# A change to a kernel

A Trainium2 kernel in Tile. Each change is traced through the code before it is run; then its result is given, and at the end why.

## The inputs

From the reference program:

~~~python
D_MODEL = 1024
BATCH = 1
SEQ = 1024
DEPTH = 1
DEC_BATCH = 8
DEC_SEQ = 1
PAST_LEN = 2048
PAGE_SIZE = 128
WINDOWS = (128, 512, 2048)
DILATIONS = (1, 4, 16)
N_GROUPS = 3
H_G = 8
DH_A = 64
A_GROUP = H_G * DH_A
A_QKV = N_GROUPS * A_GROUP
Q_BLOCK = 128
NH_B = 4
DK_B = 256
B_WIDTH = NH_B * DK_B
CONV_B = 4
MLSTM_CHUNK = 64
D_FF = 2816
CONV_F = 3
NUM_BUCKETS = 32
MAX_DISTANCE = 2048
RMS_EPS = 1e-6
IN_SIZES = (A_QKV, A_QKV, A_QKV, B_WIDTH, B_WIDTH, B_WIDTH, B_WIDTH, NH_B, NH_B, D_MODEL, D_MODEL)
IN_COLS = 3 * A_QKV + 4 * B_WIDTH + 2 * NH_B + 2 * D_MODEL
kernel_name = 'dilated_attn_mlstm_gated_hybrid_step'
_drawn_inputs = setup_inputs
def setup_inputs(seed: int = 0) -> dict:
    key = jax.random.key(seed)
    ks = jax.random.split(key, 32)
    f32 = jnp.float32
    def nrm(i, shape, scale):
        return scale * jax.random.normal(ks[i], shape, f32)
    lens = [min(w, PAST_LEN) for w in WINDOWS]
    i_bias = nrm(20, (DEPTH, NH_B), 0.1)
    f_bias = jnp.linspace(3.0, 6.0, NH_B, dtype=f32)[None, :] + nrm(21, (DEPTH, NH_B), 0.1)
    return {
        'x_prompt': nrm(0, (BATCH, SEQ, D_MODEL), 1.0),
        'x_sample': nrm(1, (DEC_BATCH, DEC_SEQ, D_MODEL), 1.0),
        'cache_kv_w128': nrm(2, (DEPTH, DEC_BATCH, lens[0], 2, H_G, DH_A), 1.0),
        'cache_kv_w512': nrm(3, (DEPTH, DEC_BATCH, lens[1], 2, H_G, DH_A), 1.0),
        'cache_kv_w2048': nrm(4, (DEPTH, DEC_BATCH, lens[2], 2, H_G, DH_A), 1.0),
        'state_mlstm_conv': nrm(5, (DEPTH, DEC_BATCH, CONV_B - 1, 2 * B_WIDTH), 1.0),
        'state_mlstm_C': nrm(6, (DEPTH, DEC_BATCH, NH_B, DK_B, DK_B), 0.1),
        'state_mlstm_n': nrm(7, (DEPTH, DEC_BATCH, NH_B, DK_B), 0.1),
        'state_mlstm_m': nrm(8, (DEPTH, DEC_BATCH, NH_B), 1.0),
        'state_ffn_conv': nrm(9, (DEPTH, DEC_BATCH, CONV_F - 1, 2 * D_FF), 1.0),
        'rel_bias': nrm(10, (NUM_BUCKETS, N_GROUPS * H_G), 0.2),
        'norm1_g': 1.0 + nrm(11, (DEPTH, D_MODEL), 0.02),
        'w_in': nrm(12, (DEPTH, D_MODEL, IN_COLS), D_MODEL ** -0.5),
        'mconv_w': nrm(13, (DEPTH, CONV_B, 2 * B_WIDTH), CONV_B ** -0.5),
        'mconv_b': nrm(14, (DEPTH, 2 * B_WIDTH), 0.02),
        'mgate_b': jnp.stack([i_bias, f_bias], axis=1),
        'w_pa': nrm(15, (DEPTH, A_GROUP, D_MODEL), A_GROUP ** -0.5),
        'w_pb': nrm(16, (DEPTH, B_WIDTH, D_MODEL), B_WIDTH ** -0.5),
        'w_o': nrm(17, (DEPTH, D_MODEL, D_MODEL), D_MODEL ** -0.5),
        'norm2_g': 1.0 + nrm(18, (DEPTH, D_MODEL), 0.02),
        'w_up': nrm(19, (DEPTH, D_MODEL, 2 * D_FF), D_MODEL ** -0.5),
        'fconv_w': nrm(22, (DEPTH, CONV_F, 2 * D_FF), CONV_F ** -0.5),
        'fconv_b': nrm(23, (DEPTH, 2 * D_FF), 0.02),
        'w_down': nrm(24, (DEPTH, D_FF, D_MODEL), D_FF ** -0.5),
        'final_norm_g': 1.0 + nrm(25, (D_MODEL,), 0.02),
    }
def setup_inputs(seed=0):
    import zlib
    import numpy as np
    out = dict(_drawn_inputs(seed))
    spreads = {}
    factors = {'rel_bias': 3.809, 'norm2_g': 2.885, 'fconv_b': 3.689, 'final_norm_g': 2.805}
    for name, (base, spread) in spreads.items():
        noise = np.random.default_rng([zlib.crc32(name.encode()), seed]).standard_normal(out[name].shape)
        drawn = base * np.exp(spread * noise) if base else spread * noise
        out[name] = jnp.asarray(drawn.astype(out[name].dtype))
    for name, factor in factors.items():
        out[name] = (out[name] * factor).astype(out[name].dtype)
    return out
~~~

## The kernel

This version passes the check below. Parts that the changes do not touch are left out, as marked.

~~~python
from contextlib import ExitStack
import math
import concourse.bass as bass
import concourse.tile as tile
from concourse import mybir
from concourse._compat import with_exitstack
F32 = mybir.dt.float32
F32R = mybir.dt.float32r
ACTF = mybir.ActivationFunctionType
ALU = mybir.AluOpType
AX = mybir.AxisListType
S = 1024
NB = 8
T = S + NB
DM = 1024
# ... lines 16 to 21 left out
CQB, CKB, CVB, COB, CIF, CGA, CGB = 4608, 5632, 6656, 7680, 8704, 8712, 9736
DFF = 2816
NFF = DFF // 128
# ... lines 25 to 41 left out
):
# ... lines 43 to 48 left out
    dram = ctx.enter_context(tc.tile_pool(name="dram", bufs=1, space=bass.MemoryType.DRAM))
    const = ctx.enter_context(tc.tile_pool(name="const", bufs=1))
# ... lines 51 to 53 left out
    c2 = ap_stack.enter_context(tc.tile_pool(name="c2", bufs=1, reuse_waits="tile"))
    ap_ = ap_stack.enter_context(tc.tile_pool(name="ap", bufs=NA, reuse_waits="tile"))
    class Phase:
# ... lines 57 to 59 left out
        def next(self):
            self.close()
            self.stack = ExitStack()
            self.pool = self.stack.enter_context(tc.tile_pool(name=f"wk{self.n}", bufs=3, reuse_waits="tile"))
            self.n += 1
# ... lines 65 to 68 left out
        def tile(self, *a, **k):
            return self.pool.tile(*a, **k)
    wk = Phase()
    wk.next()
    pp = ctx.enter_context(tc.tile_pool(name="pp", bufs=3, space=bass.MemoryType.PSUM))
    px = ctx.enter_context(tc.tile_pool(name="px", bufs=5, space=bass.MemoryType.PSUM))
    def A(name, cols=T, dt=F32):
        return ap_.tile([128, cols], dt, tag="A", name=name)
# ... lines 77 to 79 left out
    def X(name):
        return px.tile([128, 512], F32, tag="x", name=name)
    def dma_w(out, in_):
        nc.sync.dma_start(out=out, in_=in_)
    def dma_in(out, in_):
        nc.gpsimd.dma_start(out=out, in_=in_)
    def dma_out(out, in_):
        nc.gpsimd.dma_start(out=out, in_=in_)
    in_order = tc.keep_in_program_order
    vec_d = dram.tile([24, 384], F32, name="vec_d")
    rep_d = [dram.tile([n, 128, 384], F32, name=f"rep_d{i}") for i, n in enumerate((2, 6, 8, 8))]
    gate_d = dram.tile([8, S], F32, name="gate_d")
    gates_d = dram.tile([8, NB], F32, name="gates_d")
    mprow_d = dram.tile([32, 2], F32, name="mprow_d")
    mprev_d = dram.tile([4, 8], F32, name="mprev_d")
    mx_d = dram.tile([32, 128], F32, name="mx_d")
    dec_d = dram.tile([32, 1], F32, name="dec_d")
    scs_d = dram.tile([32, 3], F32, name="scs_d")
    ss = const.tile([128, 16], F32, name="ss")
    ident = const.tile([128, 128], F32, name="ident")
    maskT = c2.tile([128, 128], F32, name="maskT")
# ... lines 101 to 103 left out
    def load_x(i):
        xn[i] = A(f"xn{i}")
# ... lines 106 to 111 left out
    gbc = A("gbc")
    dma_w(gbc[:, 0:DM], _bcast(norm1_g, 0, [[0, 128], [1, DM]]))
    dma_w(ident, cst[:, 0:128])
# ... lines 115 to 131 left out
    def split_w(raw, k, m, pin=False):
        if pin and pin == "A":
            hi, lo = A("whi", 1024, F32R), A("wlo", 1024, F32R)
# ... lines 135 to 140 left out
    def split(raw, hi, lo, n, pin=False):
        a = nc.scalar.copy(hi[:, 0:n], raw[:, 0:n])
        b = nc.vector.tensor_tensor(out=lo[:, 0:n], in0=raw[:, 0:n], in1=hi[:, 0:n].bitcast(F32), op=ALU.subtract)
        if pin:
            in_order(a)
            in_order(b)
# ... lines 147 to 159 left out
        ps = X("ppx") if wide and ci else pp.tile([128, 512], F32, tag="pp", name="pp")
# ... lines 161 to 166 left out
    junk = [A("junk0"), A("junk1")]
    hT = acts_kt
    o = in_order
    rst = [wk.tile([128, 4], F32, tag="rst", name="rst", bufs=9) for _ in range(9)]
# ... lines 171 to 186 left out
    def norm1_c(i):
# ... lines 188 to 190 left out
        for k0 in (0, 4):
            ps = X("pxt")
            for k in range(4):
                nc.tensor.transpose(ps[:, k * 128:k * 128 + n], xn[i][0:n, (k0 + k) * 128:(k0 + k + 1) * 128], ident[0:n, 0:n])
            pv = ps.rearrange("p (k t) -> p k t", t=128)[:, :, 0:n]
            hi, lo = act_hi[:, k0:k0 + 4, t0:t0 + n], act_lo[:, k0:k0 + 4, t0:t0 + n]
            o(nc.scalar.copy(hi, pv))
            parts.append((lo, pv, hi))
        return parts
    def norm1_d(parts):
        for lo, pv, hi in parts:
            o(nc.vector.tensor_tensor(out=lo, in0=pv, in1=hi.bitcast(F32), op=ALU.subtract))
# ... lines 203 to 205 left out
    raws.append(raw_w(w_in2[:, AQ:AQ + 128]))
    raws.append(raw_w(w_in2[:, 2 * AQ:2 * AQ + 128]))
# ... lines 208 to 210 left out
    rb = c2.tile([33, 24], F32, name="rb")
    dma_w(rb[0:32, :], rel_bias)
    nc.vector.memset(rb[32:33, :], 1.0)
    ohA = [A("oh"), A("oh")]
# ... lines 215 to 218 left out
    for i in range(9):
# ... lines 220 to 225 left out
        if i in (1, 2, 3):
            first_w.append(split_w(*raws[len(first_w)], pin="A" if i == 3 else True))
    e4 = const.tile([128, 32], F32, name="e4")
    nc.vector.tensor_reduce(out=e4, in_=ident.rearrange("p (c i) -> p i c", c=4), axis=AX.X, op=ALU.add)
# ... lines 230 to 232 left out
    nc.tensor.transpose(pg[:, 0:8], g2row, ident[0:8, 0:8])
    gT = const.tile([128, 8], F32, name="gT")
    nc.vector.tensor_copy(gT, pg[:, 0:8])
    wk.next()
    def wt(shape, name):
        return wk.tile(shape, F32, tag=name, name=name, bufs=1)
    for g in range(3):
        oh = ohA[g // 2][0:33, (g % 2) * 384:(g % 2 + 1) * 384]
        pv = X("pv")
        nc.tensor.matmul(pv[0:8, 0:384], rb[:, g * 8:(g + 1) * 8], oh, start=True, stop=True)
        if g % 2 == 0:
            vecs = A("vec")
        vec = vecs[0:8, (g % 2) * 384:(g % 2 + 1) * 384]
        nc.vector.tensor_copy(vec, pv[0:8, 0:384])
# ... lines 247 to 253 left out
    nc.vector.tensor_copy(rbx, rb.rearrange("k (i h) -> k i h", h=2).unsqueeze(2).to_broadcast([33, 12, 8, 2]))
    pz = wt([128, 3, 256], "pz")
    nc.gpsimd.memset(pz, 0.0)
    qk16 = wt([128, 3, 8, 2], "qk16")
    nc.gpsimd.memset(qk16, 0.0)
    pd = wt([16, 3, 32], "pd")
    nc.gpsimd.memset(pd, 0.0)
    smp = wt([128, 4, 3, 3, 8], "smp")
    stn_d = [dram.tile([S, 12], F32, name=f"stn_d{p}") for p in range(4)]
# ... lines 263 to 268 stand in the diff
    class Unit:
        def __init__(self, pair, g, st):
            self.pair, self.g, self.st = pair, g, st
        def steps(self):
            pair, g = self.pair, self.g
            d = DIL[g]
            self.qkv = [A("qT"), A("kT"), A("vT")]
            evacs = []
            for kind, dst in enumerate(self.qkv):
                def evac(ci, t0, n, ps, kind=kind, dst=dst):
                    npm = min(n, S - t0)
                    if g == 0:
                        dv, sv = dst[:, t0:t0 + npm], ps[:, 0:npm]
                    else:
                        dv = dst[:, 0:S].rearrange("p (r u) -> p r u", r=d)[:, :, t0 // d:(t0 + npm) // d]
                        sv = ps[:, 0:npm].rearrange("p (u r) -> p r u", r=d)
                    if kind == 0:
                        nc.scalar.mul(dv, sv, -0.125)
                    elif kind == 1:
                        nc.scalar.copy(dv, sv)
                    else:
                        nc.vector.tensor_copy(dv, sv)
                    if npm < n:
                        if kind == 0:
                            nc.vector.tensor_scalar(out=smp[:, pair, kind, g, :], in0=ps[:, npm:n], scalar1=-0.125, scalar2=None, op0=ALU.mult)
                        else:
                            nc.vector.tensor_copy(smp[:, pair, kind, g, :], ps[:, npm:n])
                evacs.append(evac)
            if pair == 0 and g == 0:
                for ci in range(len(CHUNKS)):
                    for k in range(3):
                        proj_chunk(first_w[k], hT, evacs[k], ci)
                        yield
            else:
                for kind, evac in enumerate(evacs):
                    col = kind * AQ + g * 512 + pair * 128
                    w = load_w(w_in2[:, col:col + 128])
                    for ci in range(len(CHUNKS)):
                        proj_chunk(w, hT, evac, ci)
                        yield
            attn_tiles(self)
        def slots(self):
            return attn_slots(self)
    def attn_tiles(un):
        pair, g = un.pair, un.g
        qT, kT, vT = un.qkv
        vn = A("vn")
        kn = A("kn")
        keep = ((7,), (1, 3, 5, 7), tuple(range(8)))[g]
        for src, dst, blks in ((vT, vn, tuple(range(8))), (kT, kn, keep)):
            for b0 in range(0, len(blks), 4):
                bl = blks[b0:b0 + 4]
                pt = X("ptr")
                for i, b in enumerate(bl):
                    nc.tensor.transpose(pt[:, i * 128:(i + 1) * 128], src[:, b * 128:(b + 1) * 128], ident)
# ... lines 324 to 331 left out
                else:
                    nc.scalar.copy(dv, sv)
        for kv, src in ((0, kn), (1, vn)):
# ... lines 335 to 337 left out
            elif g == 1:
# ... lines 339 to 344 left out
        for hd in range(2):
            gh = g * 8 + pair * 2 + hd
# ... lines 347 to 354 left out
            bias.append(bt)
        un.vn, un.bias = vn, bias
    def attn_slots(un):
# ... lines 358 to 364 stand in the diff
            prev = (g == 0 and b > 0) or (g == 1 and b % 2 == 1)
            nk = 2 if prev else 1
            return nk, b - (nk - 1)
        G = 4 if g == 2 else 2
        groups = [range(b, b + G) for b in range(0, 8, G)]
        def chained(ms):
            for m in ms:
                in_order(m)
        def stage_s(bs):
            ss_ = [X("s"), X("s")]
            at, c = {}, 0
            for b in bs:
                at[b] = c
                c += span(b)[0] * 128
            def matmuls():
                for b in bs:
                    nk, k0 = span(b)
                    kw = nk * 128
                    for hd in range(2):
                        pr = slice(hd * 64, (hd + 1) * 64)
                        yield nc.tensor.matmul(ss_[hd][:, at[b]:at[b] + kw], qT[pr, b * 128:(b + 1) * 128], kT[pr, k0 * 128:k0 * 128 + kw], start=True, stop=True)
            chained(matmuls())
            for b in bs:
                kw = span(b)[0] * 128
                for hd in range(2):
                    sb = wk.tile([128, 256], F32, tag="sb", name="sb", bufs=8)
                    cm = (g * 8 + b) * 4 + hd
                    cl = (g * 8 + b) * 4 + 2 + hd
                    nc.vector.tensor_tensor_reduce(
                        out=sb[:, 0:kw], in0=ss_[hd][:, at[b]:at[b] + kw], in1=bias[hd][:, 256 - kw:256], scale=1.0, scalar=3e38,
                        op0=ALU.add, op1=ALU.min, accum_out=st[:, cm:cm + 1],
                    )
                    nc.scalar.activation(out=sb[:, 0:kw], in_=sb[:, 0:kw], func=ACTF.Exp, scale=-1.0, bias=st[:, cm:cm + 1], accum_out=st[:, cl:cl + 1])
                    live[(b, hd)] = sb
        def stage_t(bs):
            work = [(b, hd, i) for b in bs for hd in range(2) for i in range(span(b)[0])]
            banks = [work[i:i + 4] for i in range(0, len(work), 4)]
            pts = {}
            def matmuls():
                for bank in reversed(banks):
                    pt = X("pt")
                    for x, (b, hd, i) in reversed(list(enumerate(bank))):
                        yield nc.tensor.transpose(pt[:, x * 128:(x + 1) * 128], live[(b, hd)][:, i * 128:(i + 1) * 128], ident)
# ... lines 408 to 413 left out
            for b in bs:
                for hd in range(2):
                    live.pop((b, hd))
            live[bs] = pts
        def stage_v(bs):
            pts = live.pop(bs)
            def matmuls():
                for b in bs:
# ... lines 422 to 426 left out
                    for i in range(nk):
                        kb = k0 + i
                        for hd in range(2):
                            pr = slice(hd * 64, (hd + 1) * 64)
                            yield nc.tensor.matmul(
                                po[pr, bi * 128:(bi + 1) * 128], vn[:, kb * 128 + hd * 64:kb * 128 + hd * 64 + 64],
                                pts[(b, hd, i)], start=(i == 0), stop=(i == nk - 1),
                            )
            chained(matmuls())
            for b in bs:
# ... lines 437 to 440 left out
                if g == 0:
                    nc.any.tensor_copy(oT[:, half * 512:(half + 1) * 512], po)
                else:
                    hr = d // 2
                    dv = oT[:, 0:S].rearrange("p (u r) -> p r u", r=d)[:, half * hr:(half + 1) * hr, :]
                    nc.any.tensor_copy(dv, po.rearrange("p (r u) -> p r u", r=hr))
        n = len(groups)
        for x in range(n + 2):
            if x < n:
                stage_s(groups[x])
            if 0 <= x - 2 < n:
# ... lines 452 to 457 stand in the diff
            sv = st[:, g * 32:(g + 1) * 32].rearrange("p (b k) -> p b k", k=4)
            if g == 0:
                dma_out(_bcast(stn_d[pair][:, :], 0, [[12, 128], [1536, 8], [1, 4]]), sv)
            elif g == 1:
# ... lines 462 to 464 left out
                for q in range(2):
                    dma_out(_bcast(stn_d[pair][:, :], q * 12 + 8, [[192, 64], [24, 8], [1, 4]]), sv[q * 64:(q + 1) * 64])
    def combine_b(pair):
# ... lines 468 to 473 stand in the diff
        in_order(tt(out=M, in0=nm[0], in1=nm[1], op=ALU.min))
        tt(out=M, in0=M, in1=nm[2], op=ALU.min)
        e = [fw[:, 2 + g] for g in range(3)]
# ... lines 477 to 482 stand in the diff
        tt(out=den, in0=el[0], in1=el[1], op=ALU.add)
        tt(out=den, in0=den, in1=el[2], op=ALU.add)
        nc.vector.reciprocal(den, den)
# ... lines 486 to 533 stand in the diff
        sb = wk.tile([16, 387], F32, tag="ssb", name="ssb", bufs=1)
        nc.scalar.copy(sb, pb[0:16, 0:387])
# ... lines 536 to 565 stand in the diff
        for g in range(3):
            vt = vts[g]
# ... lines 568 to 577 stand in the diff
        for hd in range(2):
# ... lines 579 to 584 stand in the diff
    def gates_proj():
        dma_w(maskT, cst[:, 128:256])
        gsb = A("gsb")
        gb_sb = c2.tile([8, 1], F32, name="gb_sb")
# ... lines 589 to 594 left out
    def gates_log():
        ig = G("ig")
        fx = G("fx")
        for dst, r0 in ((ig, 0), (fx, 4)):
            dma_in(dst[:, 0:128], gate_d[r0:r0 + 4, :].rearrange("h (c t) -> (h c) t", t=128))
            dma_in(dst[:, 128:129], gates_d[r0:r0 + 4, :].rearrange("h (b u) -> (h b) u", u=1))
        lf = G("lf")
# ... lines 602 to 609 stand in the diff
        nc.vector.tensor_tensor(out=gb, in0=ga, in1=ga, op=ALU.mult)
        nc.vector.tensor_scalar(out=gc, in0=gb, scalar1=1.0 / 17.0, scalar2=1.0 / 15.0, op0=ALU.mult, op1=ALU.add)
# ... lines 612 to 617 stand in the diff
        def scan(src, op, name):
            cur = src
            for i, d in enumerate((1, 2, 4, 8, 16, 32, 64)):
                nxt = G(f"{name}{i}")
# ... lines 622 to 650 stand in the diff
        nc.vector.tensor_copy(rows[:, 0:128], aa[:, 0:128])
        nc.scalar.activation(out=rows[:, 128:256], in_=mxx[:, 0:128], func=ACTF.Exp, scale=-1.0, bias=mprev)
        nmxl = c2.tile([32, 1], F32, name="nmxl")
        nc.vector.tensor_scalar(out=nmxl, in0=mxx[:, 127:128], scalar1=-1.0, scalar2=None, op0=ALU.mult)
        nc.scalar.activation(out=rows[:, 256:384], in_=aa[:, 0:128], func=ACTF.Exp, bias=nmxl)
        emt = G("emt")
        nc.vector.tensor_tensor(out=emt[:, 0:128], in0=bcum[:, 0:128], in1=mxx[:, 0:128], op=ALU.add)
        nc.scalar.activation(out=rows[:, 384:512], in_=emt[:, 0:128], func=ACTF.Exp, scale=-1.0)
        decr = c2.tile([32, 1], F32, name="decr")
        nc.scalar.activation(out=decr, in_=mprev, func=ACTF.Exp, bias=nmxl)
        dma_out(dec_d[:, :], decr)
# ... lines 662 to 670 stand in the diff
        nc.vector.tensor_scalar(out=scs[:, 5:6], in0=scs[:, 4:5], scalar1=-1.0, scalar2=None, op0=ALU.mult)
        nc.scalar.activation(out=scs[:, 0:1], in_=scs[:, 3:4], func=ACTF.Exp, bias=scs[:, 5:6])
        nc.scalar.activation(out=scs[:, 1:2], in_=ig[:, 128:129], func=ACTF.Exp, bias=scs[:, 5:6])
        nc.scalar.activation(out=scs[:, 2:3], in_=scs[:, 5:6], func=ACTF.Exp)
        for h in range(4):
# ... lines 676 to 681 stand in the diff
        dma_in(decb, _bcast(dec_d[:, :], 0, [[0, 128], [1, 32]]))
        sc8 = c2.tile([8, 4, 3], F32, name="sc8")
        dma_in(sc8, scs_d[:, :].rearrange("(h b) k -> b h k", b=8))
        scb = c2.tile([128, 96], F32, name="scb")
        dma_in(scb, _bcast(scs_d[:, :], 0, [[0, 128], [1, 96]]))
        scb3 = scb.rearrange("p (h b k) -> p h b k", b=8, k=3)
        pcx = X("pcx")
        for i in range(4):
            nc.tensor.transpose(pcx[:, i * 32:(i + 1) * 32], rows[:, i * 128:(i + 1) * 128], ident[0:32, 0:32])
        gcol = c2.tile([128, 128], F32, name="gcol")
        nc.vector.tensor_copy(gcol, pcx[:, 0:128])
        return gcol, decb, sc8, scb3
    tga_d = dram.tile([DM, T], F32, name="tga_d")
    tgb_d = dram.tile([512, T], F32, name="tgb_d")
# ... lines 696 to 699 left out
    def gate_steps(dst_d, col0, js):
        for j in js:
            tg = A("tga")
            def evac(ci, t0, n, ps, tg=tg):
                nc.scalar.activation(out=tg[:, t0:t0 + n], in_=ps[:, 0:n], func=ACTF.Tanh, scale=0.5)
            w = load_w(w_in2[:, col0 + j * 128:col0 + (j + 1) * 128])
            for ci in range(len(CHUNKS)):
                proj_chunk(w, hT, evac, ci)
                yield
            dma_out(dst_d[j * 128:(j + 1) * 128, :], tg[:, 0:T])
    def gate_a(j):
        tg = A("tga")
        gate(tg, CGA + j * 128)
        dma_out(tga_d[j * 128:(j + 1) * 128, :], tg[:, 0:T])
    def gate_b(j):
        tg = A("tgb0")
        gate(tg, CGB + j * 128)
        dma_out(tgb_d[j * 128:(j + 1) * 128, :], tg[:, 0:T])
    def rows_load(srcs, alloc):
        tiles, c = [], 128
        for src in srcs:
            n, at = src.shape[0], 0
            while at < n:
                if c == 128:
                    tiles.append([alloc(), 0])
                    c = 0
                step = min(n - at, 128 - c)
                dma_w(tiles[-1][0][c:c + step, :], src[at:at + step, :])
                c += step
                at += step
                tiles[-1][1] = c
        return tiles
    def rows_T(tiles, out):
        p0 = 0
        for t, cnt in tiles:
            ps = X("prow")
            in_order(nc.tensor.transpose(ps[:, 0:cnt], t[0:cnt, :], ident[0:cnt, 0:cnt]))
            nc.scalar.copy(out[:, p0:p0 + cnt], ps[:, 0:cnt])
            p0 += cnt
# ... lines 739 to 794 stand in the diff
        pair, g = divmod(stage, 3)
        if g == 0:
            st = sts[pair] if pair < 2 else wk.tile([128, 96], F32, tag="st", name="st", bufs=2)
        units.append(Unit(pair, g, st))
    for _ in units[0].steps():
        pass
    gates_proj()
    for stage in range(12):
# ... lines 803 to 826 stand in the diff
                dma_out(kvs[g][0].rearrange("b o k h c -> b (o k) (h c)")[:, kv, pair * 128:(pair + 1) * 128], sn_d[pair][(kv + 1) * 24 + g * 8:(kv + 1) * 24 + g * 8 + 8, :])
    wk.next()
    ut = c2.tile([128, 11, 16], F32, name="ut")
    qm = c2.tile([128, 2, 256], F32, name="qm")
# ... lines 831 to 833 left out
    def conv_in(j, col, scl):
        u = A("u", UW)
# ... lines 836 to 838 left out
        def evac(ci, t0, n, ps):
            npm = min(n, S - t0)
            nc.scalar.copy(u[:, 3 + t0:3 + t0 + npm], ps[:, 0:npm])
            if npm < n:
                nc.scalar.copy(sv[:, :, 3], ps[:, npm:n])
# ... lines 844 to 846 left out
        z = A("z", ZW)
# ... lines 848 to 850 left out
        th = A("th", ZW)
# ... lines 852 to 854 left out
    class Head:
        def __init__(self, h):
            self.h = h
            self.q, self.k, self.o = [None, None], [None, None], [None, None]
            self.vt = [None, None]
            self.va = {}
            self.C = [None, None]
            self.kw, self.P, self.num = {}, {}, {}
            self.new = wk.tile([128, 4, 2, 8], F32, tag="new", name="new", bufs=2)
            self.steps = [
                lambda: self.qk(1, 0), lambda: self.qk(1, 1), lambda: self.qk(0, 0), lambda: self.qk(0, 1),
                lambda: self.v(0), lambda: self.v(1), lambda: self.ogate(0), lambda: self.ogate(1),
            ]
# ... lines 868 to 873 left out
        def ogate(self, f):
            o = A("tO")
# ... lines 876 to 881 left out
        def v(self, f):
            vt = A("vTm")
            def evac(ci, t0, n, ps):
                nc.scalar.copy(vt[:, t0:t0 + n], ps[:, 0:n])
# ... lines 886 to 889 left out
        def weights(self):
            WT = A("WT")
            dma_in(WT[:, 0:S], _bcast(mx_d[:, :], self.h * 1024, [[0, 128], [1, 1024]]))
            w3 = WT[:, 0:S].rearrange("p (c t) -> p c t", t=128)
            nc.vector.tensor_tensor(out=w3, in0=w3, in1=maskT.unsqueeze(1).to_broadcast([128, 8, 128]), op=ALU.add)
# ... lines 895 to 898 left out
        def stage_a(self, c):
            i = self.h * 8 + c
            cs = slice(c * 128, (c + 1) * 128)
            pk = X("pkm")
            for f in range(2):
                nc.tensor.transpose(pk[:, f * 128:(f + 1) * 128], self.k[f][:, cs], ident)
            for f in range(2):
                nc.tensor.transpose(pk[:, 256 + f * 128:256 + (f + 1) * 128], self.vt[f][:, cs], ident)
# ... lines 907 to 913 left out
            for f in range(2):
                nc.tensor.matmul(s[:, 0:128], self.k[f][:, cs], self.q[f][:, cs], start=(f == 0), stop=(f == 1))
# ... lines 916 to 918 left out
        def stage_b(self, c):
            i = self.h * 8 + c
            cs = slice(c * 128, (c + 1) * 128)
            va, kw, P = self.va.pop(c), self.kw.pop(c), self.P.pop(c)
            num = wk.tile([128, 257], F32, tag="num", name="num", bufs=2)
            if c:
                ni = X("ni")
                for f in range(2):
                    nc.tensor.matmul(ni[:, 0:257], self.q[f][:, cs], self.C[f], start=(f == 0), stop=(f == 1))
# ... lines 928 to 949 left out
        def stage_c(self, c):
            cs = slice(c * 128, (c + 1) * 128)
            hn = self.num.pop(c)
            ph = X("ph")
            bt = wk.tile([128, 2, 128], F32, tag="bt", name="bt", bufs=2)
            for f in range(2):
                nc.tensor.transpose(ph[:, f * 128:(f + 1) * 128], hn[:, f * 128:(f + 1) * 128], ident)
            for f in range(2):
                nc.vector.scalar_tensor_tensor(out=bt[:, f, :], in0=self.o[f][:, cs], scalar=1.0, in1=ph[:, f * 128:(f + 1) * 128], op0=ALU.add, op1=ALU.mult)
            dma_out(bT_d[self.h * 256:(self.h + 1) * 256, cs].rearrange("(f p) t -> p f t", p=128), bt)
# ... lines 960 to 980 left out
        def new_tokens(self, stage):
# ... lines 982 to 985 left out
            if stage == 0:
                self.nat = []
                for w in range(3):
                    ps = X("pnat")
                    t = t8(f"nat{w}")
                    for f in range(2):
                        nc.tensor.transpose(ps[0:8, f * 128:(f + 1) * 128], new[:, w, f, :], ident)
                    nc.vector.tensor_copy(t, ps[0:8, 0:256])
                    self.nat.append(t)
# ... lines 995 to 998 left out
                self.vms = dram.tile([8, 256], F32, name=f"vms{h}")
# ... lines 1000 to 1003 left out
            if stage == 1:
# ... lines 1005 to 1020 left out
            if stage == 1:
                self.c0 += [self.load_state(b) for b in range(4, NB)]
            if stage in (1, 2):
                self.vb = A("vb", 1024)
                dma_in(self.vb, _bcast(self.vms[:, :], (stage - 1) * 1024, [[0, 128], [1, 1024]]))
                for b in range(4 * (stage - 1), 4 * stage):
# ... lines 1027 to 1036 left out
            if stage == 3:
                c8, v8 = self.c8, self.nat[2]
                nc.vector.tensor_scalar(out=v8, in0=v8, scalar1=c8[:, 2:3], scalar2=None, op0=ALU.mult)
                ns = wk.tile([128, 256], F32, tag="kw", name="ns", bufs=2)
# ... lines 1041 to 1060 left out
        after = Head(h + 1) if h < 3 else None
# ... lines 1062 to 1066 left out
        ps = X("put")
# ... lines 1068 to 1086 left out
    xp = ctx.enter_context(tc.tile_pool(name="xp", bufs=8, reuse_waits="tile"))
    wk.next()
    def M16(name, dt=F32):
        return wk.tile([128, T], dt, tag="M16", name=name, bufs=16)
    def R(name):
        return wk.tile([128, T], F32, tag="R", name=name, bufs=2)
# ... lines 1093 to 1104 left out
    for j in range(KT):
        mg.append(xp.tile([128, T], F32, tag="x1", name="mg"))
# ... lines 1107 to 1115 left out
        def evac_a(ci, t0, n, ps, tg=mg[j]):
# ... lines 1117 to 1120 left out
        def evac_b(ci, t0, n, ps, tg=tgb[j], m=mg[j]):
# ... lines 1122 to 1135 left out
    ps = X("pxs")
# ... lines 1137 to 1155 left out
        def evac_o(ci, t0, n, ps, j=j, xt=xt, xj=xj, finish=finish):
# ... lines 1157 to 1190 left out
        ps = X("prb")
# ... lines 1192 to 1198 left out
        return wk.tile([128, cols], dt, tag="A3", name=name, bufs=NF)
# ... lines 1200 to 1276 left out
        ps = pp.tile([128, 512], F32, tag="pp", name="ppd") if banks[0] % 2 else X("ppd")
# ... lines 1278 to 1299 left out
    steps = [(j, half) for j in range(NFF) for half in range(2)]
# ... lines 1301 to 1351 left out
def kernel(**inputs):
# ... lines 1353 to 1359 left out
    for name in _INS:
        a = _np.ascontiguousarray(inputs[name])
        arrays[f"in_{name}_dram"] = a
        args.append(nc.dram_tensor(f"in_{name}_dram", a.shape, _mybir.dt.from_np(a.dtype), kind="ExternalInput").ap())
    for name, a in zip(("cst", "oneh"), _constants()):
        arrays[f"in_{name}_dram"] = a
        args.append(nc.dram_tensor(f"in_{name}_dram", a.shape, F32, kind="ExternalInput").ap())
    for i, shape in enumerate(_OUTS):
        args.append(nc.dram_tensor(f"out_{i}_dram", shape, F32, kind="ExternalOutput").ap())
# ... lines 1369 to 1372 left out
~~~

## The check

Each version is built for the chip and then run in the instruction-level simulator with its race detector on. The run must end, and the outputs must be finite and agree with the reference within bounds. A version can fail by a data race, a semaphore race, a deadlock, NaN or inf, wrong values, a read of memory that it has not written, or a refusal by the build. The simulator fills memory that was never written with NaN and refuses most reads of bytes that still belong to an earlier tile. Tile gives a tile its slot at its first write; tiles of one tag take their slots in the order in which the code first writes them, while other ready work may be reordered; a deadlock over slots is found when the kernel is built.

## Change 1, to the kernel above

~~~diff
--- before.py
+++ after.py
@@ -263,6 +263,7 @@
     f_d = [dram.tile([48, 128], F32, name=f"f_d{p}") for p in range(4)]
     sn_d = [dram.tile([72, 128], F32, name=f"sn_d{p}") for p in range(4)]
     aT_d = dram.tile([512, T], F32, name="aT_d")
+    o_d = [[dram.tile([128, S], F32, name=f"o_d{p}_{g}") for g in range(3)] for p in range(4)]
     bT_d = dram.tile([DM, T], F32, name="bT_d")
     def perm(ap, g):
         return ap.rearrange("p (r u) -> p u r", r=DIL[g]) if g else ap
@@ -358,7 +359,7 @@
         pair, g, st = un.pair, un.g, un.st
         d = DIL[g]
         (qT, kT, _), vn, bias = un.qkv, un.vn, un.bias
-        oT = un.oT = A("oT")
+        oT = A("oT")
         live = {}
         pos = [None, None]
         def span(b):
@@ -452,6 +453,8 @@
                 stage_v(groups[x - 2])
             if 0 <= x - 1 < n:
                 stage_t(groups[x - 1])
+            if x == n + 1:
+                dma_out(o_d[pair][g][:, :], oT[:, 0:S])
             yield
     def combine_a(pair, st):
         for g in range(3):
@@ -468,6 +471,7 @@
         tt = nc.vector.tensor_tensor
         sg = wk.tile([128, 8, 3, 2, 2], F32, tag="sg", name="sg", bufs=2)
         dma_in(sg.rearrange("p b g k h -> p b (g k h)"), _bcast(stn_d[pair][:, :], 0, [[12, 128], [1536, 8], [1, 12]]))
+        yield
         fw = wk.tile([128, 8, 8, 2], F32, tag="fw", name="fw", bufs=2)
         M, den = fw[:, 0], fw[:, 1]
         nm = [sg[:, :, g, 0, :] for g in range(3)]
@@ -477,6 +481,7 @@
         for g in range(3):
             tt(out=e[g], in0=M, in1=nm[g], op=ALU.subtract)
         nc.scalar.activation(out=fw[:, 2:5], in_=fw[:, 2:5], func=ACTF.Exp)
+        yield
         el = [fw[:, 5 + g] for g in range(3)]
         for g in range(3):
             tt(out=el[g], in0=e[g], in1=sg[:, :, g, 1, :], op=ALU.mult)
@@ -486,48 +491,76 @@
         ff = wk.tile([128, 3, 2, 8], F32, tag="ff", name="ff", bufs=2)
         for g in range(3):
             tt(out=ff[:, g].rearrange("p h b -> p b h"), in0=e[g], in1=den, op=ALU.mult)
+        yield
         ps = X("pst")
         nc.tensor.transpose(ps[0:48, 0:128], ff.rearrange("p g h b -> p (g h b)"), ident)
         fr = wk.tile([48, 128], F32, tag="fr", name="fr", bufs=2)
-        nc.vector.tensor_copy(fr, ps[0:48, 0:128])
+        nc.scalar.copy(fr, ps[0:48, 0:128])
         dma_out(f_d[pair][:, :], fr)
-    def combine_c(pair, oT):
+        yield
+    def combine_c(pair):
         tt = nc.vector.tensor_tensor
-        for g in range(3):
-            t = A("fbc")
+        acc = None
+        loaded = {}
+        def load(g):
+            t, v = A("fbc"), A("ob")
             dma_in(t[:, 0:S], _bcast(f_d[pair][:, :], g * 2048, [[1024, 2], [0, 64], [1, 1024]]))
-            in_order(tt(out=oT[g][:, 0:S], in0=oT[g][:, 0:S], in1=t[:, 0:S], op=ALU.mult))
-        tt(out=oT[0][:, 0:S], in0=oT[0][:, 0:S], in1=oT[1][:, 0:S], op=ALU.add)
-        tt(out=oT[0][:, 0:S], in0=oT[0][:, 0:S], in1=oT[2][:, 0:S], op=ALU.add)
-        dma_out(aT_d[pair * 128:(pair + 1) * 128, 0:S], oT[0][:, 0:S])
+            dma_in(v[:, 0:S], o_d[pair][g][:, :])
+            loaded[g] = t, v
+        load(0)
+        yield
+        load(1)
+        yield
+        for g in range(3):
+            t, v = loaded.pop(g)
+            in_order(tt(out=v[:, 0:S], in0=v[:, 0:S], in1=t[:, 0:S], op=ALU.mult))
+            if g == 0:
+                acc = v
+                load(2)
+            else:
+                tt(out=acc[:, 0:S], in0=acc[:, 0:S], in1=v[:, 0:S], op=ALU.add)
+            if g == 2:
+                dma_out(aT_d[pair * 128:(pair + 1) * 128, 0:S], acc[:, 0:S])
+            yield
     def sample_a(pair):
         ps = X("psn")
         nc.tensor.transpose(ps[0:72, 0:128], smp[:, pair].rearrange("p k g b -> p (k g b)"), ident)
         sn = wk.tile([72, 128], F32, tag="sn", name="sn", bufs=2)
         nc.vector.tensor_copy(sn, ps[0:72, 0:128])
         dma_out(sn_d[pair][:, :], sn)
-    def sample_b(pair):
+    def sample_steps(pair):
         tt = nc.vector.tensor_tensor
         sc = wk.tile([128, 3, 16], F32, tag="sc", name="sc", bufs=2)
-        for g in range(3):
+        kq = {}
+        def load(g):
             kt = A("kt", 1024)
             W = min(WIN[g], 2048)
             dma_w(kt.rearrange("p (b c) -> p b c", b=8), _bcast(caches[g], pair * 128, [[DIL[g] * 1024, 128], [W * 1024, 8], [1, 128]]))
             qb = A("qb", 1024)
             dma_in(qb, _bcast(sn_d[pair][:, :], g * 1024, [[0, 128], [1, 1024]]))
+            kq[g] = kt, qb
+        load(0)
+        yield
+        load(1)
+        yield
+        for hd in range(2):
+            pr = slice(hd * 64, (hd + 1) * 64)
+            tt(out=qk16[pr, :, :, hd], in0=smp[pr, pair, 0], in1=smp[pr, pair, 1], op=ALU.mult)
+        vd = wk.tile([128, 3, 8, 2], F32, tag="vd", name="vd", bufs=1)
+        nc.vector.tensor_copy(vd, smp[:, pair, 2].unsqueeze(3).to_broadcast([128, 3, 8, 2]))
+        yield
+        for g in range(3):
+            kt, qb = kq.pop(g)
             in_order(tt(out=qb, in0=qb, in1=kt, op=ALU.mult))
             nc.vector.tensor_reduce(out=sc[:, g, :], in_=qb.rearrange("p (i c) -> p i c", c=64), axis=AX.X, op=ALU.add)
-        return sc
-    def sample_c(pair, sc):
-        tt = nc.vector.tensor_tensor
+            if g == 0:
+                load(2)
+            yield
         vts = []
         for g in range(3):
             vts.append(A("vt", 1024))
             W = min(WIN[g], 2048)
             dma_w(vts[g].rearrange("p (b c) -> p b c", b=8), _bcast(caches[g], 512 + pair * 128, [[DIL[g] * 1024, 128], [W * 1024, 8], [1, 128]]))
-        for hd in range(2):
-            pr = slice(hd * 64, (hd + 1) * 64)
-            tt(out=qk16[pr, :, :, hd], in0=smp[pr, pair, 0], in1=smp[pr, pair, 1], op=ALU.mult)
         pb = X("psb")
         for g in range(3):
             nc.tensor.matmul(pb[0:16, g * 129:(g + 1) * 129], rbx[:, g * 4 + pair].rearrange("k b h -> k (b h)"), ohs[:, g, :], start=True, stop=True)
@@ -536,30 +569,31 @@
         psc = X("psc")
         for g in range(3):
             nc.tensor.transpose(psc[0:16, g * 129:g * 129 + 128], sc[:, g, :], ident)
+        for g in range(3):
             nc.tensor.matmul(psc[0:16, g * 129 + 128:g * 129 + 129], qk16[:, g].rearrange("p b h -> p (b h)"), ones[:, 0:1], start=True, stop=True)
+        yield
         s4 = wk.tile([16, 4], F32, tag="s4", name="s4", bufs=2)
         nc.vector.tensor_tensor_reduce(out=sb, in0=psc[0:16, 0:387], in1=sb, scale=1.0, scalar=3e38, op0=ALU.add, op1=ALU.min, accum_out=s4[:, 0:1])
         nc.scalar.activation(out=sb, in_=sb, func=ACTF.Exp, scale=-1.0, bias=s4[:, 0:1], accum_out=s4[:, 1:2])
+        yield
         nc.vector.reciprocal(s4[:, 2:3], s4[:, 1:2])
         nc.vector.tensor_scalar(out=sb, in0=sb, scalar1=s4[:, 2:3], scalar2=None, op0=ALU.mult)
-        return sb, vts
-    def sample_d(pair, sb, vts):
         sb3 = sb.rearrange("p (g j) -> p g j", g=3)
+        for g in range(3):
+            nc.vector.tensor_scalar(out=pd[:, g, 0:16], in0=ident[0:16, 0:16], scalar1=sb3[:, g, 128:129], scalar2=None, op0=ALU.mult)
+        yield
         ppt = X("ppt")
         for g in range(3):
             nc.tensor.transpose(ppt[:, g * 16:(g + 1) * 16], sb3[:, g, 0:128], ident[0:16, 0:16])
+        pv = X("pv16")
+        for g in range(3):
+            nc.tensor.transpose(pv[0:16, g * 128:(g + 1) * 128], vd[:, g].rearrange("p b h -> p (b h)"), ident)
         for g in range(3):
             pzv = _bcast(pz[:, g, :], 0, [list(pz.ap[0]), [34, 8], [1, 2]])
             nc.vector.tensor_copy(pzv, ppt[:, g * 16:(g + 1) * 16].rearrange("p (b h) -> p b h", h=2))
-        vd = wk.tile([128, 3, 8, 2], F32, tag="vd", name="vd", bufs=1)
-        nc.vector.tensor_copy(vd, smp[:, pair, 2].unsqueeze(3).to_broadcast([128, 3, 8, 2]))
-        pv = X("pv16")
-        for g in range(3):
-            nc.tensor.transpose(pv[0:16, g * 128:(g + 1) * 128], vd[:, g].rearrange("p b h -> p (b h)"), ident)
         v16 = wk.tile([16, 384], F32, tag="v16", name="v16", bufs=1)
         nc.scalar.copy(v16, pv[0:16, 0:384])
-        for g in range(3):
-            nc.vector.tensor_scalar(out=pd[:, g, 0:16], in0=ident[0:16, 0:16], scalar1=sb3[:, g, 128:129], scalar2=None, op0=ALU.mult)
+        yield
         po = X("pos")
         for g in range(3):
             nc.tensor.matmul(po[0:32, 0:128], pd[:, g, :], v16[:, g * 128:(g + 1) * 128], start=(g == 0), stop=False)
@@ -568,10 +602,10 @@
             for b in range(NB):
                 c = b % 4
                 m = nc.tensor.matmul(po[32 * c:32 * c + 32, 0:128], pz[:, g, b * 32:(b + 1) * 32], vt[:, b * 128:(b + 1) * 128], start=(g == 0 and b == c and c > 0), stop=(g == 2 and b >= 4))
-                if b:
-                    in_order(m)
+                in_order(m)
         so = wk.tile([128, 128], F32, tag="dg", name="so", bufs=2)
         nc.vector.tensor_copy(so, po[:, 0:128])
+        yield
         pt = X("pso")
         nc.tensor.matmul(pt[:, 0:16], so, e4[:, 0:16], start=True, stop=True)
         asT = wk.tile([128, 8], F32, tag="asT", name="asT", bufs=1)
@@ -579,6 +613,7 @@
             pr = slice(hd * 64, (hd + 1) * 64)
             nc.vector.tensor_copy(asT[pr, :], pt[pr, 0:16].rearrange("p (b h) -> p h b", h=2)[:, hd, :])
         dma_out(aT_d[pair * 128:(pair + 1) * 128, S:T], asT)
+        yield
     gt = {}
     def G(name, n=129):
         return wk.tile([32, n], F32, tag="gate", name=name, bufs=8)
@@ -602,8 +637,10 @@
         ga = G("ga")
         gb = G("gbt")
         gc = G("gct")
+        yield
         in_order(nc.vector.scalar_tensor_tensor(out=ga, in0=fx, scalar=-1.0, in1=fx, op0=ALU.mult, op1=ALU.min))
         nc.scalar.activation(out=ga, in_=ga, func=ACTF.Exp)
+        yield
         nc.vector.tensor_scalar(out=gb, in0=ga, scalar1=2.0, scalar2=None, op0=ALU.add)
         nc.vector.reciprocal(gb, gb)
         nc.vector.tensor_tensor(out=ga, in0=ga, in1=gb, op=ALU.mult)
@@ -612,6 +649,8 @@
         for d in (13, 11, 9, 7, 5, 3, 1):
             nc.vector.tensor_tensor(out=gc, in0=gc, in1=gb, op=ALU.mult)
             nc.vector.tensor_scalar(out=gc, in0=gc, scalar1=1.0 / d, scalar2=None, op0=ALU.add)
+            if d % 3 == 1:
+                yield
         nc.vector.tensor_tensor(out=gc, in0=gc, in1=ga, op=ALU.mult)
         nc.vector.tensor_scalar(out=lf, in0=fx, scalar1=0.0, scalar2=None, op0=ALU.min)
         nc.vector.scalar_tensor_tensor(out=lf, in0=gc, scalar=-2.0, in1=lf, op0=ALU.mult, op1=ALU.add)
@@ -622,29 +661,38 @@
                 nc.vector.tensor_copy(nxt[:, 0:d], cur[:, 0:d])
                 nc.vector.tensor_tensor(out=nxt[:, d:128], in0=cur[:, d:128], in1=cur[:, 0:128 - d], op=op)
                 cur = nxt
+                if d in (2, 16, 64):
+                    yield
             return cur
-        bcum = scan(lf, ALU.add, "cs")
+        bcum = yield from scan(lf, ALU.add, "cs")
         aa = G("aa")
         nc.vector.tensor_tensor(out=aa[:, 0:128], in0=ig[:, 0:128], in1=bcum[:, 0:128], op=ALU.subtract)
-        amax = scan(aa, ALU.max, "cm")
+        amax = yield from scan(aa, ALU.max, "cm")
         gt.update(ig=ig, lf=lf, bcum=bcum, aa=aa, amax=amax)
         lastc = c2.tile([32, 2], F32, name="lastc")
         nc.vector.tensor_copy(lastc[:, 0:1], bcum[:, 127:128])
         nc.vector.tensor_copy(lastc[:, 1:2], amax[:, 127:128])
         dma_out(mprow_d[:, :], lastc)
+        yield
     def gates_max():
         l4 = c2.tile([4, 16], F32, name="l4")
         dma_in(l4, mprow_d[:, :].rearrange("(h c) k -> h (c k)", c=8))
         mp4 = c2.tile([4, 9], F32, name="mp4")
         nc.vector.memset(mp4[:, 0:1], 0.0)
+        yield
         for c in range(8):
             in_order(nc.vector.scalar_tensor_tensor(out=mp4[:, c + 1:c + 2], in0=l4[:, 2 * c + 1:2 * c + 2], scalar=mp4[:, c:c + 1], in1=l4[:, 2 * c:2 * c + 1], op0=ALU.max, op1=ALU.add))
         dma_out(mprev_d[:, :], mp4[:, 0:8])
         dma_out(mmp.rearrange("o b h -> h (o b)"), mp4[:, 8:9])
+        yield
     def gates_rows():
         ig, lf, bcum, aa, amax = (gt[k] for k in ("ig", "lf", "bcum", "aa", "amax"))
         mprev = c2.tile([32, 1], F32, name="mprev")
         dma_in(mprev, mprev_d[:, :].rearrange("h (c u) -> (h c) u", u=1))
+        m0 = c2.tile([32, 1], F32, name="m0")
+        for h in range(4):
+            dma_in(m0[h * 8:(h + 1) * 8, :], st_m[0][:, h:h + 1])
+        yield
         mxx = G("mxx")
         in_order(nc.vector.tensor_scalar(out=mxx[:, 0:128], in0=amax[:, 0:128], scalar1=mprev, scalar2=None, op0=ALU.max))
         rows = A("rows")[0:32, 0:512]
@@ -662,9 +710,7 @@
         negmx = G("negmx")
         nc.vector.tensor_scalar(out=negmx[:, 0:128], in0=mxx[:, 0:128], scalar1=-1.0, scalar2=None, op0=ALU.mult)
         dma_out(mx_d[:, :], negmx[:, 0:128])
-        m0 = c2.tile([32, 1], F32, name="m0")
-        for h in range(4):
-            dma_in(m0[h * 8:(h + 1) * 8, :], st_m[0][:, h:h + 1])
+        yield
         scs = c2.tile([32, 8], F32, name="scs")
         nc.vector.tensor_tensor(out=scs[:, 3:4], in0=lf[:, 128:129], in1=m0, op=ALU.add)
         nc.vector.tensor_tensor(out=scs[:, 4:5], in0=scs[:, 3:4], in1=ig[:, 128:129], op=ALU.max)
@@ -676,6 +722,7 @@
             dma_out(mms[0][:, h:h + 1], scs[h * 8:(h + 1) * 8, 4:5])
         dma_out(scs_d[:, :], scs[:, 0:3])
         gt["rows"] = rows
+        yield
     def gates_cols():
         rows = gt["rows"]
         decb = c2.tile([128, 32], F32, name="decb")
@@ -739,56 +786,66 @@
         return out
     def row_tile():
         return wk.tile([128, 128], F32, tag="rowsT", name="rowsT", bufs=4)
-    def weave(slots, steps, n):
-        slots = list_of(slots)
+    def weave(unit, steps, n, plan):
+        slots, ns, at = (unit.slots(), 4 if unit.g == 2 else 6, 0) if unit else (iter(()), 0, 0)
         for i in range(n):
-            while slots.todo and slots.at * n <= i * slots.n:
-                slots.run()
+            if at * n <= i * ns and at < ns:
+                next(slots, None)
+                at += 1
+            for gen in plan.get(i, ()):
+                next(gen, None)
             next(steps, None)
-        while slots.todo:
-            slots.run()
-        for _ in steps:
-            pass
-    class list_of:
-        def __init__(self, unit):
-            self.n = 4 if unit.g == 2 else 6
-            self.at = 0
-            self.gen = unit.slots()
-        @property
-        def todo(self):
-            return self.at < self.n
-        def run(self):
-            next(self.gen, None)
-            self.at += 1
-    def extras(stage):
+        for gen in (slots, steps):
+            for _ in gen:
+                pass
+    def tables_steps():
+        mcv_r = rows_load([mconv_w[0].rearrange("i (j p) -> (i j) p", p=128), mconv_b.rearrange("o (j p) -> (o j) p", p=128)], row_tile)
+        mst_r = rows_load([st_conv[0].rearrange("b i (j p) -> (b i j) p", p=128)], row_tile)
+        yield
+        mcv = got["mcv"] = rows_T(mcv_r, c2.tile([128, 80], F32, name="mcv"))
+        m3 = mcv.rearrange("p (i j) -> p i j", j=16)
+        nc.vector.tensor_scalar(out=m3[:, :, 0:8], in0=m3[:, :, 0:8], scalar1=0.5, scalar2=None, op0=ALU.mult)
+        nc.vector.tensor_scalar(out=m3[:, :, 8:16], in0=m3[:, :, 8:16], scalar1=1.0 / 32.0, scalar2=None, op0=ALU.mult)
+        yield
+        got["mst"] = rows_T(mst_r, c2.tile([128, 384], F32, name="mst"))
+        yield
+    def plan_of(stage):
         pair, g = divmod(stage, 3)
+        plan = {}
+        def at(gen, *steps):
+            for i in steps:
+                plan.setdefault(i, []).append(gen)
         if pair:
             if g == 0:
-                combine_b(pair - 1)
-                got["sc"] = sample_b(pair - 1)
+                got["cb"], got["sa"], got["cc"] = combine_b(pair - 1), sample_steps(pair - 1), combine_c(pair - 1)
+                at(got["cb"], 0, 4, 5, 7)
+                at(got["sa"], 1, 2, 3, 6, 8)
             elif g == 1:
-                combine_c(pair - 1, got["oT"][pair - 1])
-                got["sb"] = sample_c(pair - 1, got["sc"])
+                at(got["sa"], 0, 2, 3, 5, 6, 8)
+                at(got["cc"], 3, 5, 8)
             else:
-                sample_d(pair - 1, *got["sb"])
+                at(got["sa"], 1)
+                at(got["cc"], 3, 6)
         if stage == 1:
-            gates_log()
+            got["gl"] = gates_log()
+            at(got["gl"], *range(9))
         elif stage == 2:
-            gates_max()
+            at(got["gl"], *range(9))
+            got["gm"] = gates_max()
+            at(got["gm"], 8)
         elif stage == 3:
-            gates_rows()
-        elif stage == 5:
-            got["gates"] = gates_cols()
+            at(got["gm"], 1)
+            got["gr"] = gates_rows()
+            at(got["gr"], 3)
+        elif stage == 4:
+            at(got["gr"], 4, 7)
         elif stage == 7:
-            got["mcv_r"] = rows_load([mconv_w[0].rearrange("i (j p) -> (i j) p", p=128), mconv_b.rearrange("o (j p) -> (o j) p", p=128)], row_tile)
-            got["mst_r"] = rows_load([st_conv[0].rearrange("b i (j p) -> (b i j) p", p=128)], row_tile)
+            got["tb"] = tables_steps()
+            at(got["tb"], 0)
         elif stage == 8:
-            mcv = got["mcv"] = rows_T(got["mcv_r"], c2.tile([128, 80], F32, name="mcv"))
-            m3 = mcv.rearrange("p (i j) -> p i j", j=16)
-            nc.vector.tensor_scalar(out=m3[:, :, 0:8], in0=m3[:, :, 0:8], scalar1=0.5, scalar2=None, op0=ALU.mult)
-            nc.vector.tensor_scalar(out=m3[:, :, 8:16], in0=m3[:, :, 8:16], scalar1=1.0 / 32.0, scalar2=None, op0=ALU.mult)
-            got["mst"] = rows_T(got["mst_r"], c2.tile([128, 384], F32, name="mst"))
-    got = {"oT": {}}
+            at(got["tb"], 2, 7)
+        return plan
+    got = {}
     sts = [wk.tile([128, 96], F32, tag="st", name="st", bufs=2) for _ in range(2)]
     units = []
     for stage in range(12):
@@ -803,24 +860,24 @@
         pair, g = divmod(stage, 3)
         un = units[stage]
         if stage < 11:
-            weave(un, units[stage + 1].steps(), 9)
+            weave(un, units[stage + 1].steps(), 9, plan_of(stage))
         else:
-            weave(un, gate_steps(tga_d, CGA, range(2)), 6)
+            weave(un, gate_steps(tga_d, CGA, range(2)), 6, plan_of(stage))
         if g == 2:
-            got["oT"][pair] = [units[pair * 3 + i].oT for i in range(3)]
             combine_a(pair, un.st)
             sample_a(pair)
-        extras(stage)
+        if stage == 5:
+            got["gates"] = gates_cols()
     gcol, decb, sc8, scb3 = got["gates"]
     mcv3 = got["mcv"].rearrange("p (i j) -> p i j", j=16)
     mst4 = got["mst"].rearrange("p (b i j) -> p j b i", b=8, i=3)
-    combine_b(3)
-    sc = sample_b(3)
-    gate_a(2)
-    sb = sample_c(3, sc)
-    gate_a(3)
-    sample_d(3, *sb)
-    combine_c(3, got["oT"][3])
+    cb, sa, cc = combine_b(3), sample_steps(3), combine_c(3)
+    weave(None, gate_steps(tga_d, CGA, (2, 3)), 6, {
+        0: (sa, cb, sa, sa), 1: (cb, sa), 2: (cb, sa), 3: (cb, sa, sa), 4: (sa, cc), 5: (sa, sa, cc),
+    })
+    for gen in (sa, cc):
+        for _ in gen:
+            pass
     for g in range(3):
         for kv in range(2):
             for pair in range(4):
~~~

### Trace

1. The diff, hunk by hunk.
 - New DRAM tiles `o_d[p][g]`, `[128, S]`.
 - `oT` becomes a local tag-A tile. At `x == n + 1` it is stored to `o_d`.
 - `combine_b` becomes a generator, and `fr` is now copied by ScalarE.
 - `combine_c` becomes a generator. It reloads `o_d` into `ob` and `f_d` into `fbc` (both tag A), sums into `acc`, then stores to `aT_d`.
 - `sample_b/c/d` merge into `sample_steps`. `qk16`, `vd` and `pd` are written earlier, the `psc` matmuls follow all the transposes, and every `pz` matmul is pinned.
 - `gates_log`, `gates_max` and `gates_rows` become generators, and the `m0` load moves earlier.
 - `weave` takes a plan. `tables_steps` and `plan_of` replace `extras`.
 - The driver loop and the tail for pair 3 are rewritten.

2. `o_d`. For g 0 and 1, G=2 gives n=4, so `x` runs 0..5. For g 2, G=4 gives n=2, so `x` runs 0..3. At `x = n + 1`, `stage_v(groups[n-1])` has just been traced, so both halves of `oT` are written before `dma_out(o_d[pair][g][:, :], oT[:, 0:S])`. `weave` takes slots when `at * n <= i * ns`. With n=9, ns=6 this happens at i = 0, 2, 3, 5, 6, 8, which is all six. With n=9, ns=4 it happens at i = 0, 3, 5, 7. With n=6, ns=4 it happens at i = 0, 2, 3, 5. Any remainder of `slots` and `steps` is drained. Every `o_d` is written in full.

3. `combine_b` has four yields: after the `sg` load, the Exp, `ff`, and the `f_d` store. The plan `at(got["cb"], 0, 4, 5, 7)` gives four advances in a 9-trip stage. Thus `f_d` is stored at trip 7 of the g=0 stage, ahead of the first `fbc` load in the g=1 stage. `stn_d` is complete, because `combine_a` ran after the previous stage. The ScalarE read of PSUM in `nc.scalar.copy(fr, ps[0:48, 0:128])` is legal: the Trainium skill's PSUM page allows ScalarE reads there. This part closes.

4. `sample_steps` has yields after load 0, load 1, `qk16`/`vd`, g0, g1, g2, `psc`, Exp, `pd`, `v16`, `so` and `asT`: twelve. The plan gives 5 in g=0 (1, 2, 3, 6, 8), 6 in g=1 (0, 2, 3, 5, 6, 8) and 1 in g=2 (trip 1): twelve. The last, at trip 1, also fits a 6-trip stage. `vd` has `bufs=1`; it is written at advance 3 and last read at advance 10, before the next pair's write.

5. `psc` is a question: its bank stays open across a yield, so can the five X banks run out? At that point in g=1, one `po` may be held, plus `psc`, plus two `s` or two `pt` banks: four of five. The reader of `psc`, the `tensor_tensor_reduce`, needs no later X tile. The new order inside `psc` puts `start=True` matmuls after the transposes. That clears written-bits and not data (PSUM page of the Trainium skill), so the transposed columns survive. It closes.

6. The `po` accumulation keeps its start flags. `start=(g == 0 and b == c and c > 0)` opens quadrants 1..3, and the `pd` matmul at g=0 opens quadrant 0. Pinning b=0 too only adds order.

7. Gates. `gates_log` yields twice before the polynomial, then at d = 13, 7, 1 (each `d % 3 == 1`), then 3 + 3 in the scans, then once: twelve. Stage 1 gives 9 and stage 2 gives 9, so `mprow_d` is stored at stage 2, trip 2. `gates_max` reads it at stage 2, trip 8 and stores `mprev_d` at stage 3, trip 1. `gates_rows` loads that at stage 3, trip 3, then advances at stage 4, trips 4 and 7. `gt["rows"]` is set before `gates_cols()` after stage 5. `scan` is entered with `yield from` and returns `cur`. Order and counts agree.

8. Tables: three yields, advanced at stage 7 trip 0 and stage 8 trips 2 and 7. Row tiles: 80 rows make one tile and 384 rows make three, so four tiles for `bufs=4`. Both stages have 9 trips.

9. `combine_c` yields after load 0, load 1, g=0, g=1 and g=2: five advances. The plan gives `at(got["cc"], 3, 5, 8)` in g=1 and `at(got["cc"], 3, 6)` in g=2. The fifth advance is the one that does the g=2 multiply, the last add and `dma_out(aT_d[pair * 128:(pair + 1) * 128, 0:S], acc[:, 0:S])`.
 - Handling pair 0: g=1 is stage 4 and g=2 is stage 5. `weave(..., 9, plan_of(5))` has i = 0..8, so trip 6 exists and the store is issued.
 - Handling pair 1: stage 8, again 9 trips, and the store is issued.
 - Handling pair 2: stages 10 and 11. Stage 10 has 9 trips, so three advances. Stage 11 runs `weave(un, gate_steps(tga_d, CGA, range(2)), 6, plan_of(stage))`, where i = 0..5. Trip 3 makes the fourth advance. Key 6 of the plan is never looked up.

10. Does anything else advance that generator? The end of `weave` drains only `for gen in (slots, steps)`. The tail makes fresh objects, `cb, sa, cc = combine_b(3), sample_steps(3), combine_c(3)`, and `for gen in (sa, cc)` drains those. The old object stays in `got["cc"]`, and no printed line touches it again. Pair 2's fifth part is therefore never traced.

11. What is left unwritten? `aT_d` is `[512, T]`. Rows 256..383, columns 0..1023 are written only by that store. `sample_steps(2)` writes columns S..T of those rows, and its twelfth advance does happen at stage 11, trip 1. Nothing in the printed code fills the block otherwise. The block carries the prompt attention result of pair 2, which goes through `w_pa` into the merged output. The lines loading `aT_d` are left out, but it is the only store of that result. `aT_d` is a DRAM tile that does have writes, and the build has no evident ground to refuse it.

12. Tail for pair 3: `cb` gets 4 advances (trips 0..3), `sa` gets 10 and then is drained, and `cc` starts at trip 4, after `f_d[3]` is stored at trip 3. All complete. Tag A: the new peak, in stage 4, is about 15 tiles (3 `vt`, 4 of `fbc`/`ob`, `oT`, 3 current, 3 next, `rows`). `NA` is on a line left out, so no total can be closed. The opening phase already names 9 `xn`, `gbc`, 2 `junk`, 2 `oh` and `whi`/`wlo` in that tag.

13. Weighing. The missing fifth advance is certain on every schedule, since it is plain Python counting: key 6 against six trips. The memory was never written, so the simulator's fill makes it NaN. The load of `aT_d` reads that NaN, and every prompt row depends on it, because each token's sum contracts over pair 2's rows. Being named as an unwritten read is the nearby alternative. The fill is NaN, and the refusal described concerns bytes of an earlier tile, so non-finite values are the more likely first sign. The slot question of step 12 is only possible, and ranks below.

Verdict before the run: it produces NaN or inf (chance of passing: 3 in 100).

### Result

The version produced NaN or inf.

~~~text
NonfiniteError: aT_d_409 has 131072 nan elements, 99.2248062015504%
~~~

## Trying a fix

Steps 9 to 11 found it. The 131072 NaN elements of aT_d_409 are 128 by 1024, pair 2's prompt block; 99.2248% is 1024 of 1032 columns. A repair must make combine_c(2)'s fifth advance fall inside stage 11's six trips, after trip 3.

~~~diff
--- before.py
+++ after.py
@@ -826,5 +826,5 @@
             else:
                 at(got["sa"], 1)
-                at(got["cc"], 3, 6)
+                at(got["cc"], 3, 5)
         if stage == 1:
             got["gl"] = gates_log()
~~~

Trip 5 exists in stages 5, 8 and 11, so every pair's fifth advance stores its block to aT_d. That advance first writes no tag-A tile, so the order of slots stays, and in stages 5 and 8 the old tiles end earlier. Its pinned multiply moves by one trip in the nine-trip stages and is new in stage 11. A deadlock over that order, or wrong values that the NaN hid, remain possible but less likely than a pass. Chance of passing: 89 in 100.

The patched version passed the check.

The run confirms that `at(got["cc"], 3, 5)` passes in the simulator; the patched version was not run on a chip. The patch cures the fault: pair 2's store is now issued, at trip 5 of stage 11. The try's "must" was too strict: draining `got["cc"]` after stage 11's `weave`, before `aT_d` is loaded, would issue the same store. It gives up no part of the change and only moves the fifth advance one trip earlier in stages 5 and 8. No other printed plan key lies outside its stage's trips.

## Why change 1 failed

A generator's part exists in the program only if an advance reaches it, so a plan key must be below the stage's trip count or the remainder must be drained. The rule comes from the code: `weave` looks up only `plan.get(i, ())` for its own trips. Before the change, `extras` called `combine_c` whole, so the store did not depend on a trip. A chip would be harmed too: the program has no store of pair 2's prompt attention, so DRAM leftovers would be used.

The trace in hindsight. The forecast before the run was right, and by the real cause. Step 9 decided it by counting the advances, step 10 closed the escape through a drain, and step 11 named the unwritten block; all three hold. The recounts of the slot trips, the twelve `sample_steps` and `gates_log` advances, and the tail's ten agree with the code. Step 5's bank count and step 12's estimate of tag A rest on left-out lines. The result settles step 13's doubt between NaN and a refused read. It also shows that the build accepted the failing version's slots; the patched version's pass, in the simulator only, covers the same reordered `psc` and `po` code.

To carry over. When straight-line calls become generators advanced by a plan keyed on loop trips, check for every generator that the advances whose keys are below their stage's trip count, the shorter last stage included, reach all its parts, or that the remainder is drained before its results are read.
